# A change to a kernel

A Trainium2 kernel in Tile. Each change is traced through the code before it is run; then its result is given, and at the end why.

## The inputs

From the reference program:

~~~python
D_MODEL = 1024
BATCH = 1
SEQ = 1024
DEPTH = 1
N_MEM = 256
EPS = 1e-6
HEAD_DIM = 64
DIL_PATTERNS = ((128, 1), (512, 4), (2048, 16))
N_GROUPS = len(DIL_PATTERNS)
ATTN_SLOTS = 4
ATTN_HEADS = N_GROUPS * ATTN_SLOTS
ATTN_WIDTH = ATTN_HEADS * HEAD_DIM
ATTN_OUT = ATTN_SLOTS * HEAD_DIM
ROT_DIM = HEAD_DIM // 4
ROPE_THETA = 500000.0
CONV_WIDTH = 768
CONV_K = 3
MEM_HEADS = 4
MEM_HEAD_DIM = 128
MEM_WIDTH = MEM_HEADS * MEM_HEAD_DIM
N_BRANCH = 3
IN_SIZES = (ATTN_WIDTH, ATTN_WIDTH, ATTN_WIDTH, CONV_WIDTH, CONV_WIDTH, CONV_WIDTH,
            MEM_WIDTH, N_BRANCH * D_MODEL)
IN_COLS = sum(IN_SIZES)
IN_SPLITS = tuple(int(c) for c in np.cumsum(IN_SIZES)[:-1])
N_EXPERT_GROUPS = 4
EXPERTS_PER_GROUP = 8
N_EXPERTS = N_EXPERT_GROUPS * EXPERTS_PER_GROUP
TOP_K = 2
EXPERT_FF = 512
MOE_BLOCK = 256
kernel_name = 'hybrid_dilated_conv_mem_hmoe_block'
~~~

The reference program's inputs, by name, type and shape:

~~~text
x: float32 [1, 1024, 1024]
mem: float32 [1, 256, 1024]
positions: int32 [1, 1024]
g_mix: float32 [1, 1024]
g_mem: float32 [1, 1024]
w_in: float32 [1, 1024, 8192]
g_qn_attn: float32 [1, 64]
g_kn_attn: float32 [1, 64]
w_conv: float32 [1, 3, 768]
w_mem_kv: float32 [1, 1024, 1024]
g_qn_mem: float32 [1, 128]
g_kn_mem: float32 [1, 128]
w_proj_attn: float32 [1, 256, 1024]
w_proj_conv: float32 [1, 768, 1024]
w_proj_mem: float32 [1, 512, 1024]
w_out: float32 [1, 1024, 1024]
g_ffn: float32 [1, 1024]
w_router_group: float32 [1, 1024, 4]
b_router_group: float32 [1, 4]
w_router_expert: float32 [1, 1024, 32]
b_router_expert: float32 [1, 32]
w_gate: float32 [1, 32, 1024, 512]
w_up: float32 [1, 32, 1024, 512]
w_down: float32 [1, 32, 512, 1024]
~~~

## The kernel

This version passes the check below. Parts that the changes do not touch are left out, as marked.

~~~python
import math
from fractions import Fraction
from contextlib import ExitStack
import numpy as np
import concourse.bass as bass
import concourse.tile as tile
from concourse import mybir
from concourse.masks import make_identity
from concourse._compat import with_exitstack
F32 = mybir.dt.float32
F32R = mybir.dt.float32r
BF = mybir.dt.bfloat16
I32 = mybir.dt.int32
U32 = mybir.dt.uint32
AF = mybir.ActivationFunctionType
OP = mybir.AluOpType
AX = mybir.AxisListType
PSUM = bass.MemoryType.PSUM
DRAM = bass.MemoryType.DRAM
P = 128
S = 1024
D = 1024
NT = S // P
KT = D // P
EPS = 1e-6
NEG = -1e30
BIG = 1e6
HD = 64
# ... lines 29 to 35 left out
C_Q, C_K, C_V = 0, 768, 1536
# ... lines 37 to 39 left out
class WStream:
    def __init__(self, nc, raw, hl, raw_bufs, hl_bufs):
        self.nc, self.raw, self.hl = nc, raw, hl
# ... lines 43 to 45 left out
    def add(self, shape, loads):
        self.specs.append((shape, loads))
        return len(self.specs) - 1
    def _load(self):
# ... lines 50 to 52 left out
        t = self.raw.tile([P, 512], F32, name="wraw", tag="wraw")
# ... lines 54 to 60 left out
    def _split(self):
        i = self.n_split
        while self.n_raw <= i:
            self._load()
        r = self.raws.pop(i)
        n = r.shape[1]
        t = self.hl.tile([P, 2, 512], F32R, name="whl", tag="whl")
        self.nc.scalar.activation(t[:, 0, :n], r, AF.Copy)
# ... lines 69 to 71 left out
        while self.n_raw < min(len(self.specs), self.n_split + self.raw_bufs):
            self._load()
    def start(self):
        while self.n_raw < min(len(self.specs), self.raw_bufs):
            self._load()
    def get(self, i):
        while self.n_split <= i:
            assert self.n_split < self.n_done + self.hl_bufs
            self._split()
        return self.parts[i]
    def done(self, i):
        assert i == self.n_done
        self.n_done += 1
        self.parts.pop(i)
        self.pump()
    def pump(self, k=1):
        while k > 0 and self.n_split < min(len(self.specs), self.n_done + self.hl_bufs):
            self._split()
            k -= 1
class Emit:
# ... lines 92 to 95 left out
    def later(self, n, fn):
        self.q.append((self.t + n, len(self.q), fn))
    def _due(self, all_=False):
        while True:
            for k, (t, _, fn) in enumerate(self.q):
                if all_ or t <= self.t:
                    self.q.pop(k)
# ... lines 103 to 106 left out
    def unit(self, fn):
        fn()
        self.t += 1
        self._due()
        for h in self.hooks:
            h()
    def flush(self):
        while self.q:
# ... lines 115 to 117 left out
def tile_hybrid_block(ctx, tc, x, mem, positions, g_mix, g_mem, w_in, g_qn_attn, g_kn_attn,
# ... lines 119 to 134 left out
    m8 = ctx.enter_context(tc.tile_pool(name="m8", bufs=2))
# ... lines 136 to 140 left out
    hbuf = dram.tile([S, D], F32, name="hbuf")
    ybuf = dram.tile([2 * S, D], F32, name="ybuf")
    kv_d = dram.tile([P, 2 * D], F32, name="kv_d")
    E = Emit()
    def a8(name, dt=F32):
        return bigA.tile([P, 2, 1024], dt, name=name, tag="a8")
# ... lines 147 to 151 left out
        return tr.tile([P, 512], F32, name=name, tag="tr")
    def smb(name="smb"):
        return sm.tile([P, 512], F32, name=name, tag="sm")
    def st(shape, name, dt=F32, bufs=None):
# ... lines 156 to 161 stand in the diff
        y = st([P, n], f"rq_y{n}")
        nc.vector.tensor_scalar(y.bitcast(I32), a.bitcast(I32), -0.5, float(0x5F3759DF),
                                op0=OP.mult, op1=OP.add)
        t = st([P, n], f"rq_t{n}")
        for _ in range(3):
            nc.vector.scalar_tensor_tensor(t, y, -0.5, y, op0=OP.mult, op1=OP.mult)
            nc.vector.tensor_tensor(t, t, a, OP.mult)
            nc.vector.scalar_tensor_tensor(y, t, 1.5, y, op0=OP.add, op1=OP.mult)
        return y
    def mm3(ps, l, r, first, last):
        (lh, ll), (rh, rl) = l, r
        nc.tensor.matmul(ps, lhsT=lh, rhs=rh, start=first, stop=False)
        nc.tensor.matmul(ps, lhsT=lh, rhs=rl, start=False, stop=False)
        nc.tensor.matmul(ps, lhsT=ll, rhs=rh, start=False, stop=last)
    def split(hi, lo, src, g=None):
        if g is None:
            nc.scalar.activation(hi, src, AF.Copy)
            nc.vector.tensor_tensor(lo, src, hi.bitcast(F32), OP.subtract)
        else:
            nc.scalar.activation(hi, src, AF.Copy, scale=g)
# ... lines 182 to 188 left out
    wraw = dense.enter_context(tc.tile_pool(name="wrawp", bufs=5))
    whl = dense.enter_context(tc.tile_pool(name="whlp", bufs=8))
    ws = WStream(nc, wraw, whl, 5, 8)
    w_in_k = w_in.rearrange("(k p) c -> p k c", p=P)
# ... lines 193 to 205 stand in the diff
        for cb in range(4):
            gch = [blk(w_in_k, 2 * c, 2, C_GATE + b * 1024 + cb * 256, 256) for c in range(4)]
            pch = [blk(wpk, 2 * c, 2, cb * 256, 256) for c in range(nk // 2)]
            W["proj", b].append((gch, pch))
    def plan_conv():
        W["conv"] = []
        for j in range(6):
            W["conv"].append([ws.add([3, 128], [
                (0, 384, (3, 128),
                 w_in_k[:, kt, C_CONV:C_CONV + 2304].rearrange("p (s c) -> p s c", s=3)
                 [:, :, j * 128:(j + 1) * 128])]) for kt in range(KT)])
    def plan_wide(key, wk, c0):
# ... lines 218 to 226 stand in the diff
    W["proj0"] = [blk(w_pa_k, 0, 2, cb * 256, 256) for cb in range(4)]
    plan_conv()
    plan_proj(1, w_proj_conv, 6)
    plan_wide("qm", w_in_k, C_QM)
    plan_proj(2, w_proj_mem, 4)
    w_out_k = w_out.rearrange("(k p) c -> p k c", p=P)
    for h in range(2):
        plan_wide(("out", h), w_out_k, h * 512)
    MH = 128
    msc = MH ** -0.5
    hT = [r8.tile([P, 2, S], F32R, name=f"hT{k}", tag="r8") for k in range(6)]
# ... lines 238 to 251 stand in the diff
        nc.gpsimd.tensor_tensor(qn, qn, g_tile[:, None, :].to_broadcast([P, 4, MH]), OP.mult)
        return qn
    xt = [a8("xt") for _ in range(4)]
    xrow = [xt[i // 2][:, i % 2] for i in range(NT)]
# ... lines 256 to 261 left out
    at = ExitStack()
    atc = at.enter_context(tc.tile_pool(name="atc", bufs=1))
    atp = at.enter_context(tc.tile_pool(name="atp", bufs=2))
    t0s = ExitStack()
    t0 = t0s.enter_context(tc.tile_pool(name="t0", bufs=1))
    junk = t0.tile([P, D], BF, name="junk")
    def square(ss, i, r):
        nc.scalar.activation(junk, r, AF.Square, accum_out=ss[:, i:i + 1])
    ssx_ = [st([P, 4], "ssr4", bufs=2) for _ in range(2)]
    def x_square(half, i):
        square(ssx_[half], i, xrow[4 * half + i])
    def x_scale(half):
        y = rsqrt(ssx_[half], 4, 1.0 / D)
        for i in range(4):
            r = xrow[4 * half + i]
            if i % 2:
                nc.scalar.activation(r, r, AF.Copy, scale=y[:, i:i + 1])
# ... lines 279 to 288 left out
    def rope_tables():
        pi_ = t0.tile([P, NT], I32, name="posi")
# ... lines 291 to 295 left out
        for j in range(8):
            nc.gpsimd.tensor_scalar(ang[:, :, j], pf, float(inv[j]), None, op0=OP.mult)
        two_pi = Fraction(62831853071795864769252867665590057683943387987502, 10 ** 49)
        MAGIC = 1.5 * 2.0 ** 23
        def parts(unit, bits, n):
            c, rem = [], unit
            for _ in range(n):
                q = Fraction(2) ** (math.floor(math.log2(float(rem))) - bits + 1)
                v = int(rem / q) * q
                c.append(float(v))
# ... lines 306 to 312 left out
        def turns(n, a, unit):
            nc.gpsimd.tensor_scalar(n, a, float(1 / unit), MAGIC, op0=OP.mult, op1=OP.add)
# ... lines 315 to 334 left out
        def sines():
            nc.vector.tensor_scalar(tt, ang, -1.0, None, op0=OP.mult)
            nc.vector.tensor_tensor(tt, ang, tt, OP.max)
            hp = float(np.float32(math.pi / 2))
            nc.vector.tensor_scalar(tt, tt, -1.0, hp, op0=OP.mult, op1=OP.add)
            nc.vector.tensor_scalar(tt, tt, float(math.pi / 2 - hp), None, op0=OP.add)
# ... lines 341 to 348 left out
    mtmp = atc.tile([P, 256], F32, name="mtmp")
    par = atc.tile([P, 128], I32, name="par")
    gkm = atc.tile([P, MH], F32, name="gkm")
    zero = atc.tile([P, 256], F32, name="zero")
# ... lines 353 to 356 left out
    def att_consts():
        nc.gpsimd.iota(jp, pattern=[[1, 256]], base=0, channel_multiplier=-1,
                       allow_small_or_imprecise_dtypes=True)
        nc.vector.tensor_scalar(mtmp, jp, 0.0, None, op0=OP.is_ge)
        nc.vector.scalar_tensor_tensor(maskI, jp, 128.0, mtmp, op0=OP.is_le, op1=OP.mult)
        nc.vector.tensor_scalar(maskE[0:64], jp[0:64, :128], 0.0, None, op0=OP.is_ge)
        nc.vector.tensor_scalar(maskE[64:128], jp[64:128, :128], 0.0, None, op0=OP.is_le)
        nc.gpsimd.iota(par, pattern=[[1, 128]], base=128, channel_multiplier=-1)
        nc.vector.tensor_scalar(par, par, 1, None, op0=OP.bitwise_and)
        nc.vector.tensor_scalar(mask3, par, 0.0, None, op0=OP.is_equal)
        for m_ in (maskI, maskE, mask3):
            nc.vector.tensor_scalar(m_, m_, -1.0, -NEG, op0=OP.add, op1=OP.mult)
        nc.gpsimd.dma_start(gkm, bc_rows(g_kn_mem, MH))
# ... lines 370 to 375 stand in the diff
    qT, kT, vv, statg = {}, {}, {}, {}
    def qk_chain(g, t, ps):
        dil = DILS[g]
        sq = smb("sq")
        nc.scalar.activation(sq, ps, AF.Square)
        ss = st([P, 8], "ss8")
        nc.vector.tensor_reduce(ss, sq.rearrange("p (h d) -> p h d", d=HD), AX.X, OP.add)
        y = rsqrt(ss, 8, 1.0 / HD)
        qn = atp.tile([P, 8, HD], F32, name="qn", tag="qn", bufs=3)
        nc.vector.tensor_tensor(qn, ps.rearrange("p (h d) -> p h d", d=HD),
                                y[:, :, None].to_broadcast([P, 8, HD]), OP.mult)
        qv = qn.rearrange("p (s h) d -> p s h d", s=2)
        nc.gpsimd.tensor_tensor(qv, qv, gqk[:, :, None, :].to_broadcast([P, 2, 4, HD]), OP.mult)
        rot = qn[:, :, 0:ROT].rearrange("p h (s e) -> p h s e", s=2)
        rA = atp.tile([P, 8, 2, 8], F32, name="rA", tag="rA", bufs=1)
        rB = atp.tile([P, 8, 2, 8], F32, name="rB", tag="rB", bufs=1)
        for o_, c in ((rA, 0), (rB, 1)):
            for s in range(2):
                nc.gpsimd.tensor_tensor(o_[:, :, s], rot[:, :, s],
                                        cs[:, c, t][:, None, :].to_broadcast([P, 8, 8]), OP.mult)
# ... lines 396 to 401 stand in the diff
                nc.tensor.transpose(p[:, c * P:(c + 1) * P], qf[:, c * P:(c + 1) * P], ident)
            n = P // dil
            L = S // dil
            for c, dst in ((0, qT[g]), (1, kT[g])):
                for pr in range(2):
                    src = p[:, (2 * c + pr) * P:(2 * c + pr + 1) * P].rearrange(
                        "p (i r) -> p r i", r=dil)
                    d = dst[:, pr].rearrange("p (r i) -> p r i", r=dil)[:, :, t * n:(t + 1) * n]
                    if c == 0:
# ... lines 411 to 419 stand in the diff
                    ws.pump(2)
                    for kt in range(4):
                        x_piece(0, kt)
                        ws.pump(kt > 0)
                ps = bank()
                for kt in range(KT):
                    w = ws.get(W["qk", g][kt])
                    mm3(ps, hcols(kt, slice(t * P, (t + 1) * P)), (w[:, 0], w[:, 1]),
                        kt == 0, kt == KT - 1)
                    if t == NT - 1:
                        ws.done(W["qk", g][kt])
                    if (g, t) == (0, 0) and kt + 4 < KT:
                        x_piece(0, kt + 4)
                        x_square(1, kt)
                        ws.pump()
                    if g == 0 and t in (2, 3) and kt % 2:
                        x_piece(1, 4 * (t - 2) + kt // 2)
                if (g, t) == (0, 0):
                    x_scale(1)
                    sines()
                    nc.sync.dma_start(xm, mem.rearrange("(a p) d -> p a d", p=P))
                qk_chain(g, t, ps)
                ws.pump()
            return u
# ... lines 444 to 451 stand in the diff
                return h[:, T * P:(T + 1) * P]
            if dil == 4:
                return h.rearrange("p (i r) -> p r i", r=4)[:, T // 2, (T % 2) * P:(T % 2 + 1) * P]
# ... lines 455 to 460 stand in the diff
                    o = (kt % 2) * 256
                    mm3(ps, (vcols(kt, 0, T), vcols(kt, 1, T)),
                        (w[:, 0, o:o + 256], w[:, 1, o:o + 256]), kt == 0, kt == KT - 1)
                    if T == NT - 1 and kt % 2:
                        ws.done(W["v", g][kt // 2])
                nc.scalar.activation(v[:, T], ps, AF.Copy)
                ws.pump()
            return u
        return [unit(T) for T in range(NT)]
    memT, mrs = [], []
    def mem_rows(kp):
        if kp == 0:
            memT.extend([b8("memT", F32R), b8("memT", F32R)])
        p = trb()
        for b_ in range(2):
            for a in range(2):
                kt = 2 * kp + b_
                nc.tensor.transpose(p[:, (2 * b_ + a) * P:(2 * b_ + a + 1) * P],
                                    xm[:, a, kt * P:(kt + 1) * P], ident)
        for b_ in range(2):
            kt = 2 * kp + b_
            v_ = memT[kt // 4].rearrange("p s (k m) -> p s k m", k=4)
            split(v_[:, 0, kt % 4], v_[:, 1, kt % 4], p[:, b_ * 256:(b_ + 1) * 256],
                  gT[:, 1, kt:kt + 1])
        if kp == 3:
# ... lines 486 to 492 stand in the diff
            ps = bank()
            for kt in range(KT):
                w = ws.get(W[key][kt])
                v_ = memT[kt // 4].rearrange("p s (k m) -> p s k m", k=4)
                c = slice(m_ * P, (m_ + 1) * P)
                mm3(ps, (v_[:, 0, kt % 4, c], v_[:, 1, kt % 4, c]), (w[:, 0], w[:, 1]),
                    kt == 0, kt == KT - 1)
                if m_ == 1:
                    ws.done(W[key][kt])
            stg = atp.tile([P, 512], F32, name="stg", tag="stg", bufs=1)
            r = mrs[0][:, m_:m_ + 1]
            if key == "mv":
# ... lines 505 to 512 stand in the diff
                    nc.vector.tensor_copy(stg, p)
# ... lines 514 to 520 stand in the diff
    for i in range(4):
        x_square(0, i)
    x_scale(0)
    def softmax_unit(ps, nh, nk, mask, qt, h0, g):
        pt = atp.tile([P, 512], F32, name="pt", tag="pt", bufs=3)
        sg = statg[g]
        for h in range(nh):
            c = slice(h * nk, (h + 1) * nk)
            nc.vector.tensor_tensor_reduce(out=pt[:, c], in0=ps[h], in1=mask, scale=1.0,
                                           scalar=-3e38, op0=OP.add, op1=OP.max,
                                           accum_out=sg[:, qt, 0, h0 + h:h0 + h + 1])
        nb = st([P, 4], "nb")
        nc.vector.tensor_scalar(nb[:, :nh], sg[:, qt, 0, h0:h0 + nh], -0.125, None, op0=OP.mult)
        for h in range(nh):
            c = slice(h * nk, (h + 1) * nk)
            nc.scalar.activation(pt[:, c], pt[:, c], AF.Exp, bias=nb[:, h:h + 1], scale=0.125,
                                 accum_out=sg[:, qt, 1, h0 + h:h0 + h + 1])
        return pt
    def pT_of(pt):
# ... lines 540 to 542 left out
        r = atp.tile([P, 512], F32, name="pTs", tag="pTs")
        nc.scalar.activation(r, p, AF.Copy)
        return r
    def att_units(g):
        dil = DILS[g]
        L = S // dil
        units = []
        q, k = qT[g], kT[g]
        v = vv[g].rearrange("p a (t c) -> p (a t) c", c=256)
# ... lines 552 to 557 left out
        def interior(r, i0, kt0, qt, pr):
            t0_ = r * L + i0
            def u():
                ps = [bank()[:, :256] for _ in range(2)]
                for h in range(2):
                    nc.tensor.matmul(ps[h],
                                     lhsT=sel(q, 2 * pr + h)[:, t0_:t0_ + P],
                                     rhs=sel(k, 2 * pr + h)[:, kt0 * P:kt0 * P + 256],
                                     start=True, stop=True)
                pt = softmax_unit(ps, 2, 256, maskI, qt, 2 * pr, g)
                def pv():
                    r_ = pT_of(pt)
                    def fin():
                        po = smb("po")
                        for h in range(2):
                            for kb in range(2):
                                c = (2 * h + kb) * P
                                nc.tensor.matmul(
                                    po[h * 64:(h + 1) * 64, :P],
                                    lhsT=v[:, kt0 + kb, (2 * pr + h) * 64:(2 * pr + h + 1) * 64],
                                    rhs=r_[:, c:c + P], start=(kb == 0), stop=(kb == 1))
                        nc.vector.tensor_copy(ov[:, pr, r, i0:i0 + P], po[:, :P])
                    E.later(1, fin)
                E.later(2, pv)
            units.append(u)
        def edge(r, kt_hi, kt_lo, qt):
            base = r * L
            def u():
                ps = four()
                for h in range(4):
                    for s, (i0, kt_) in enumerate(((L - 64, kt_hi), (0, kt_lo))):
                        nc.tensor.matmul(ps[h][s * 64:(s + 1) * 64],
                                         lhsT=sel(q, h)[:, base + i0:base + i0 + 64],
                                         rhs=sel(k, h)[:, kt_ * P:(kt_ + 1) * P],
                                         start=True, stop=True)
                pt = softmax_unit(ps, 4, P, maskE, qt, 0, g)
                def pv():
                    r_ = pT_of(pt)
                    def fin():
                        po = smb("po")
                        for h in range(4):
                            for s, kt_ in enumerate((kt_hi, kt_lo)):
                                c = (h // 2) * P + s * 64
                                nc.tensor.matmul(
                                    po[(h % 2) * 64:(h % 2 + 1) * 64, c:c + 64],
                                    lhsT=v[:, kt_, h * 64:(h + 1) * 64],
                                    rhs=r_[:, h * P + s * 64:h * P + s * 64 + 64],
                                    start=True, stop=True)
                        pv_ = po[:, :256].rearrange("p (a c) -> p a c", a=2)
                        nc.vector.tensor_copy(ov[:, :, r, L - 64:L], pv_[:, :, :64])
                        nc.vector.tensor_copy(ov[:, :, r, 0:64], pv_[:, :, 64:])
                    E.later(1, fin)
                E.later(2, pv)
            units.append(u)
        def diag(T):
            def u():
                ps = four()
                for h in range(4):
                    nc.tensor.matmul(ps[h],
                                     lhsT=sel(q, h)[:, T * P:(T + 1) * P],
                                     rhs=sel(k, h)[:, T * P:(T + 1) * P], start=True, stop=True)
                pt = softmax_unit(ps, 4, P, mask3, T, 0, g)
                def pv():
                    r_ = pT_of(pt)
                    def fin():
                        po = smb("po")
                        for h in range(4):
                            nc.tensor.matmul(
                                po[(h % 2) * 64:(h % 2 + 1) * 64, (h // 2) * P:(h // 2 + 1) * P],
                                lhsT=v[:, T, h * 64:(h + 1) * 64], rhs=r_[:, h * P:(h + 1) * P],
                                start=True, stop=True)
                        nc.vector.tensor_copy(ov[:, :, T, :],
                                              po[:, :256].rearrange("p (a i) -> p a i", a=2))
                    E.later(1, fin)
                E.later(2, pv)
            units.append(u)
# ... lines 634 to 646 left out
        return units
    def put_stats(g):
# ... lines 649 to 654 left out
            q_.dma_start(sd[0:64], sg[64:128, 7])
        elif g == 1:
            v = sd.rearrange("(i r) c -> i r c", r=4)
            q_.dma_start(v[64:192], sg[:, 0:4])
            q_.dma_start(v[192:256], sg[0:64, 4:8])
# ... lines 660 to 680 stand in the diff
        sn = ftp.tile([P, NT, 3, 2, 4], F32, name="sn")
        nc.gpsimd.dma_start(sn.rearrange("p t g a h -> p t (g a h)"),
                            stat_d.rearrange("(t p) g c -> p t (g c)", p=P))
        mx = ftp.tile([P, NT, 4], F32, name="mx")
# ... lines 685 to 690 left out
        mb = mx[:, :, None, :].to_broadcast([P, NT, 3, 4])
# ... lines 692 to 694 left out
        nc.scalar.activation(ee, ee, AF.Exp, scale=0.125)
# ... lines 696 to 701 left out
    def combine(ftp, ee, sel, oT1):
        fT = ftp.tile([12, S], F32, name="fT")
        for hf in range(2):
# ... lines 705 to 708 left out
            nc.scalar.activation(fT[:, hf * 512:(hf + 1) * 512], p[:12], AF.Copy)
        for pr in range(2):
            oT[pr] = b8("oT0", F32R) if pr == 0 else oT1
            for hf in range(2):
                def u(pr=pr, hf=hf):
                    o = slice(hf * 512, (hf + 1) * 512)
                    for g in range(3):
                        ps = bank()
                        nc.tensor.matmul(ps, lhsT=sel[:, 2 * g + pr].rearrange("p a c -> p (a c)"),
                                         rhs=fT[:, o], start=True, stop=True)
                        nc.vector.tensor_tensor(og[g][:, pr, o], og[g][:, pr, o], ps, OP.mult)
                        if g:
                            nc.gpsimd.tensor_tensor(og[0][:, pr, o], og[0][:, pr, o],
                                                    og[g][:, pr, o], OP.add)
                    split(oT[pr][:, 0, o], oT[pr][:, 1, o], og[0][:, pr, o])
                E.later(1 + 2 * pr + hf, u)
    merged = []
    def gate_steps(chunks, jj, o, last, cuts=()):
        pg = bank()
        for kt in range(KT):
            w = ws.get(chunks[kt // 2])
            c = (kt % 2) * 256 + jj * P
            mm3(pg, (w[:, 0, c:c + P], w[:, 1, c:c + P]), hcols(kt, o), kt == 0, kt == KT - 1)
            if last and kt % 2:
# ... lines 733 to 735 left out
        yield pg
    def gate_mm(*a):
        return next(gate_steps(*a))
    def proj_mm(chunks, nk, zT, jj, o, last):
        pp = bank()
        for kt in range(nk):
            w = ws.get(chunks[kt // 2])
            c = (kt % 2) * 256 + jj * P
            mm3(pp, (w[:, 0, c:c + P], w[:, 1, c:c + P]), (zT[kt][:, 0, o], zT[kt][:, 1, o]),
                kt == 0, kt == nk - 1)
            if last and kt % 2:
                ws.done(chunks[kt // 2])
# ... lines 748 to 759 stand in the diff
        def u():
            pp = proj_mm([W["proj0"][cb]], 2, oT, jj, o, last)
            m_ = merged[cb][:, jj, o]
            nc.vector.tensor_tensor(m_, pp, m_, OP.mult)
            ws.pump()
        E.unit(u)
    def project(b, nk, zT, tp_, mid=None, gates={}):
        for cb in range(4):
            gch, pch = W["proj", b][cb]
            for jj, hf, o, last in halves:
                def u(jj=jj, hf=hf, o=o, last=last, cb=cb, gch=gch, pch=pch):
                    pg = gates.pop((cb, jj, hf), None) or gate_mm(gch, jj, o, last)
                    sg = tp_.tile([P, 512], F32, name="sg", tag="sg")
                    nc.scalar.activation(sg, pg, AF.Sigmoid)
                    if mid and last and cb == 3:
                        mid()
                    pp = proj_mm(pch, nk, zT, jj, o, last)
                    m_ = merged[cb][:, jj, o]
                    nc.vector.tensor_tensor(sg, pp, sg, OP.mult)
                    nc.gpsimd.tensor_tensor(m_, m_, sg, OP.add)
# ... lines 780 to 788 stand in the diff
    with tc.tile_pool(name="oT1p", bufs=1) as o1p:
        oT1 = o1p.tile([P, 2, S], F32R, name="oT1")
        with tc.tile_pool(name="ftp", bufs=1) as ftp:
            ee, sel = group_weights(ftp)
            for g_ in gate_units[6:10]:
                E.unit(gate0(*g_))
            combine(ftp, ee, sel, oT1)
            for g_ in gate_units[10:]:
                E.unit(gate0(*g_))
            assert not E.q
        for g_ in gate_units:
            proj0(*g_)
    with tc.tile_pool(name="zp", bufs=1) as zp:
        zT = [b8(f"zT{j}", F32R) for j in range(4)]
        zT += [zp.tile([P, 2, S], F32R, name=f"zT{j}", tag=f"zT{j}") for j in range(4, 6)]
        with tc.tile_pool(name="cvp", bufs=1) as cv:
# ... lines 805 to 807 left out
            for j in range(6):
                cxs = {}
                def cpart(s, hf, j=j):
                    ps = bank()
                    o = slice(hf * 512, (hf + 1) * 512)
                    for kt in range(KT):
                        w = ws.get(W["conv"][j][kt])
# ... lines 815 to 817 left out
                        if s == 1 and hf == 1:
                            ws.done(W["conv"][j][kt])
                    if s == 0:
                        cxs[hf] = cv.tile([P, 512], F32, name="cx", tag="cx", bufs=2)
                        nc.scalar.activation(cxs[hf], ps, AF.Copy)
# ... lines 823 to 825 left out
                    else:
                        y = cv.tile([P, 512], F32, name="yc", tag="cx", bufs=2)
                        nc.scalar.activation(y, up[:, hf * 512:hf * 512 + 512], AF.Copy,
                                             scale=wc[:, j, 0:1])
# ... lines 830 to 836 left out
                for s in (0, 2, 1):
                    for hf in range(2):
                        E.unit(lambda s=s, hf=hf: cpart(s, hf))
        with tc.tile_pool(name="pjc", bufs=2) as pj:
# ... lines 841 to 845 left out
    kvs = mp.tile([P, 2 * D], F32, name="kvs")
    nc.gpsimd.dma_start(kvs, kv_d)
    kmT = kvs[:, 0:D].rearrange("p (h m) -> p h m", h=4)
    vm = kvs[:, D:2 * D].rearrange("p (k c) -> p k c", k=2)
    gqm = mp.tile([P, MH], F32, name="gqm")
    nc.gpsimd.dma_start(gqm, bc_rows(g_qn_mem, MH))
# ... lines 852 to 855 left out
    def mem_q(t):
        ps = bank()
        for kt in range(KT):
            w = ws.get(W["qm"][kt])
            mm3(ps, hcols(kt, slice(t * P, (t + 1) * P)), (w[:, 0], w[:, 1]), kt == 0, kt == KT - 1)
            if t == NT - 1:
                ws.done(W["qm"][kt])
# ... lines 863 to 866 left out
    def mem_qT(t):
        qn = mq.pop(t)
        p = trb()
        for h in range(4):
            nc.tensor.transpose(p[:, h * P:(h + 1) * P], qn[:, h], ident)
        qm = mpt.tile([P, 4, P], F32, name="qm", tag="qm", bufs=1)
        nc.scalar.activation(qm, p.rearrange("p (h m) -> p h m", h=4), AF.Copy)
        return qm
    def mem_s(t, qm):
        sps, nbs = [], []
        for hp in range(2):
# ... lines 878 to 881 left out
            nb = st([P, 2], "mnb")
            nc.vector.tensor_reduce(nb, ps.rearrange("p (h m) -> p h m", h=2), AX.X, OP.max)
            nc.vector.tensor_scalar(nb, nb, -msc, None, op0=OP.mult)
            sps.append(ps)
            nbs.append(nb)
        def softmax():
            dns = []
            for hp in range(2):
                pt = mpt.tile([P, 512], F32, name="mpP", tag="mpP", bufs=4)
                dn = st([P, 2], "mdn")
                for h in range(2):
                    c = slice(h * 256, (h + 1) * 256)
                    nc.scalar.activation(pt[:, c], sps[hp][:, c], AF.Exp, bias=nbs[hp][:, h:h + 1],
                                         scale=msc, accum_out=dn[:, h:h + 1])
                mP[t, hp] = pt
                dns.append(dn)
            for hp in range(2):
                nc.vector.reciprocal(dns[hp], dns[hp])
                pv_ = mP[t, hp].rearrange("p (h m) -> p h m", h=2)
                nc.gpsimd.tensor_tensor(pv_, pv_, dns[hp][:, :, None].to_broadcast([P, 2, 256]),
                                        OP.mult)
        return softmax
    def mem_pT(t, hp):
        pt = mP.pop((t, hp))
# ... lines 906 to 909 left out
        nc.scalar.activation(r_, p, AF.Copy)
# ... lines 911 to 924 left out
    def mem_fill(i):
        jj, hf, o, last = halves[i]
        for pg in gate_steps(W["proj", 2][0][0], jj, o, last, CUTS):
            yield
        mgates[0, jj, hf] = pg
    carry = []
    for t in range(NT + 3):
        def u(t=t):
            q = mem_q(t) if t < NT else mem_fill(t - NT)
            a, b = t - 2, t - 3
            next(q)
            qm = mem_qT(a) if 0 <= a < NT else None
            if carry:
                mem_pv(*carry.pop())
            if t == NT + 2:
                r_ = mem_pT(b, 0)
            next(q)
            soft = mem_s(a, qm) if qm is not None else None
            next(q)
            if 0 <= b and t < NT + 2:
                r_ = mem_pT(b, 0)
            if soft:
                soft()
            next(q)
            if b >= 0:
                mem_pv(b, 0, r_)
                carry.append((b, 1, mem_pT(b, 1)))
            for _ in q:
                pass
            if t < NT:
                mq[t] = head_norm(mpt, mq[t], gqm, 2)
            ws.pump()
        E.unit(u)
    mem_pv(*carry.pop())
    mps.close()
    def msplit(t):
        m_ = m8.tile([P, 2, KT, P], F32R, name="mt", tag="m8")
        for cb in range(4):
            c = slice(2 * cb, 2 * cb + 2)
            split(m_[:, 0, c], m_[:, 1, c], merged[cb][:, :, t * P:(t + 1) * P])
        return m_
# ... lines 966 to 977 left out
    xe = [post.tile([P, D], F32, name=f"xe{i}") for i in range(2)]
    wts = post.tile([P, 2, NT], F32, name="wts")
    pos = post.tile([P, NT, NE], F32, name="pos")
    toti = post.tile([P, 1], I32, name="toti")
    nx = post.tile([P, NE], F32, name="nx")
    idx = post.tile([P, NE], I32, name="idx")
    yrow = post.tile([P, NE], I32, name="yrow")
# ... lines 985 to 990 left out
    gffn = op_.tile([P, D], F32, name="gffn")
    def router_loads():
# ... lines 993 to 997 left out
        nc.gpsimd.dma_start(gffn, bc_rows(g_ffn, D))
    def router_consts():
        nc.gpsimd.tensor_tensor(wr, wr, gfT[:, :, None].to_broadcast([P, KT, 36]), OP.mult)
# ... lines 1001 to 1013 left out
        nc.gpsimd.tensor_copy(aux[:, :, 0], pcol.to_broadcast([P, NT]))
        nc.gpsimd.tensor_scalar(aux[:, :, 1], iot[:, :NT], -64.0, None, op0=OP.add)
        nc.gpsimd.tensor_scalar(prio, iot[:, 0:4], -1.0, 4.0, op0=OP.mult, op1=OP.add)
    E.later(4, router_loads)
    E.later(6, router_consts)
# ... lines 1019 to 1022 left out
    class XStream:
# ... lines 1024 to 1027 left out
        def add(self, kind, src):
            self.specs.append((kind, src))
# ... lines 1030 to 1034 left out
        def load(self, queue=nc.sync):
            kind, src = self.specs[self.n_raw]
            pool, tag = (r8, "r8") if kind == "gu" else (bigA, "a8")
# ... lines 1038 to 1041 left out
        def ahead(self):
            while self.n_raw < min(len(self.specs), self.n_rel + self.n_ahead):
                self.load()
        def piece(self, i):
            while self.n_raw <= i:
                self.load()
            return self.raws[i]
        def release(self, i):
            self.raws.pop(i)
            self.n_rel += 1
            self.ahead()
        def split(self, eng=None):
# ... lines 1054 to 1056 left out
            nc.scalar.activation(t[:, 0], src, AF.Copy)
# ... lines 1058 to 1062 left out
        def get(self, i):
            while self.n_split <= i:
                self.split()
            return self.parts[i]
        def done(self, i):
            assert i == self.n_done
            self.n_done += 1
            self.parts.pop(i)
            for _ in range(2):
# ... lines 1072 to 1090 left out
    class Routing:
        def __init__(self, pool):
            T = lambda name, sh, dt=F32: pool.tile(sh, dt, name=name)
# ... lines 1094 to 1101 left out
        def top2(self, a, b):
# ... lines 1103 to 1106 left out
            nc.vector.tensor_tensor(l_, l_, rsx[:, a:b, None].to_broadcast(bl), OP.mult)
            nc.vector.tensor_tensor(l_, l_, br[:, None, :].to_broadcast(bl), OP.add)
            nc.vector.tensor_reduce(gmx, l_[:, :, 0:4], AX.X, OP.max)
            nc.vector.tensor_tensor(oh, l_[:, :, 0:4], gmx[:, :, None].to_broadcast(b4), OP.is_ge)
            nc.vector.tensor_tensor(oh, oh, prio[:, None, :].to_broadcast(b4), OP.mult)
            gp = st([P, n], f"gp{n}", bufs=1)
            nc.vector.tensor_reduce(gp, oh, AX.X, OP.max)
            nc.vector.tensor_tensor(oh, oh, gp[:, :, None].to_broadcast(b4), OP.is_equal)
            nc.vector.tensor_scalar(oh, oh, -2.0 * NEG, NEG, op0=OP.mult, op1=OP.add)
            nc.vector.tensor_tensor(em, l_[:, :, 4:36].rearrange("p t (g e) -> p t g e", g=4),
                                    oh[:, :, :, None].to_broadcast(b48), OP.min)
# ... lines 1118 to 1124 left out
            for c in range(2):
                nc.vector.tensor_tensor(self.M[:, c, a:b], iot[:, None, :NE].to_broadcast([P, n, NE]),
                                        self.idf[:, a:b, c][:, :, None].to_broadcast([P, n, NE]),
                                        OP.is_equal)
            nc.vector.tensor_tensor(self.M[:, 0, a:b], self.M[:, 0, a:b], self.M[:, 1, a:b], OP.add)
        def ranks(self):
# ... lines 1131 to 1135 left out
            for i in range(NT - 1):
                nc.tensor.matmul(rk[:, i + 1:], lhsT=ones,
                                 rhs=M[:, 0, i][:, None, :].to_broadcast([P, NT - 1 - i, NE]),
# ... lines 1139 to 1141 left out
        def rest(self):
            T = lambda name, sh: st(sh, name, bufs=1)
# ... lines 1144 to 1148 left out
            nc.vector.tensor_tensor(gd, lg[:, :, 0:4], self.gmx[:, :, None].to_broadcast([P, NT, 4]),
                                    OP.subtract)
            nc.scalar.activation(self.ge, gd, AF.Exp)
            nc.vector.memset(nx, 0.0)
            for m_ in range(1, S // CAP):
                nc.vector.scalar_tensor_tensor(nx, pc[:, :NE], float(CAP * m_), nx, op0=OP.is_gt,
                                               op1=OP.add)
            tot = T("tot", [P, 1])
            nc.vector.tensor_reduce(tot, nx, AX.X, OP.add)
            nc.vector.tensor_copy(toti, tot)
            pg = T("pg", [P, NT])
            nc.vector.tensor_reduce(pg, self.ge, AX.X, OP.add)
            nc.vector.reciprocal(pg, pg)
            e2 = T("e2", [P, NT])
            nc.vector.tensor_tensor(e2, self.m8[:, :, 1], self.m8[:, :, 0], OP.subtract)
            nc.scalar.activation(e2, e2, AF.Exp)
# ... lines 1165 to 1167 left out
            nc.vector.tensor_tensor(wts[:, 0], pg, rs, OP.mult)
# ... lines 1169 to 1179 left out
    def slot_rows(pool, e, engs):
        RT[e] = []
        for i in range(NT):
            R = pool.tile([P, P], BF, name="R", tag="R", bufs=8)
            engs[i % len(engs)].tensor_scalar(R, iob, pos[:, i, e:e + 1], None, op0=OP.is_equal)
            RT[e].append(R)
    def pick_weight(w, c, flag):
        s2 = st([P, 2], "pw2", bufs=1)
        nc.vector.tensor_tensor(s2, c[:, 5:7], c[:, 7:9], OP.add)
        nc.vector.tensor_tensor(s2, s2, c[:, 3:5], OP.add)
        nf = st([P, 1], "pwn", bufs=1)
# ... lines 1191 to 1193 left out
    def slots(e):
# ... lines 1195 to 1197 left out
        for i, R in enumerate(RT.pop(e)):
            nc.tensor.matmul(v[:, :n], lhsT=R, rhs=aux[:, i, :n], start=False, stop=(i == NT - 1))
        es = slice(e, e + 1)
        c = st([P, 9], "slc", bufs=1)
        nc.vector.tensor_copy(c[:, :n], v[:, :n])
        nc.vector.scalar_tensor_tensor(idx[:, es], c[:, 1:2], float(P), c[:, 0:1], op0=OP.mult,
                                       op1=OP.add)
        t1 = st([P, 1], "sl1", bufs=1)
        t2 = st([P, 1], "sl2", bufs=1)
        nc.vector.scalar_tensor_tensor(t1, c[:, 1:2], float(P), c[:, 0:1], op0=OP.mult, op1=OP.add)
        nc.vector.tensor_tensor(t2, c[:, 2:3], iot[:, es], OP.not_equal)
        if e in LAST:
            rel = st([P, NT], "rel", bufs=2)
            nc.vector.tensor_scalar(rel, iot[:, :NT], -float(P), 1.0, op0=OP.mult, op1=OP.add)
            nc.vector.tensor_scalar(rel, rel, t1[:, 0:1], None, op0=OP.add)
            w = st([P, 1], "lw", bufs=2)
# ... lines 1214 to 1216 left out
        nc.vector.scalar_tensor_tensor(yrow[:, es], t2, float(S), t1, op0=OP.mult, op1=OP.add)
# ... lines 1218 to 1225 left out
    x1 = [b8("x1") for _ in range(4)]
    for i in range(4):
        nc.sync.dma_start(x1[i], x[2 * i * P:2 * (i + 1) * P].rearrange("(a p) d -> p a d", p=P))
    def scale_rows(t, y):
        h2 = H2.pop(t)
        nc.scalar.activation(h2, h2, AF.Copy, scale=y)
        nc.scalar.dma_start(hbuf[t * P:(t + 1) * P], h2)
    H2 = {}
    def tail(t, hf):
        xr = x1[t // 2][:, t % 2]
        o = slice(hf * 512, (hf + 1) * 512)
        last = late.get("tile")
        sq = smb("sq")
        nc.scalar.activation(sq, xr[:, o], AF.Square, accum_out=ssx[:, t, hf:hf + 1])
        if hf == 1:
            if t == NT - 1:
                H2[t] = m8.tile([P, 2, 1024], F32, name="late", tag="m8")[:, 0]
            elif t == NT - 2:
                H2[t] = last[:, 0]
            else:
                H2[t] = op_.tile([P, D], F32, name="h2", tag="h2", bufs=2)
            nc.gpsimd.tensor_tensor(H2[t], xr, gffn, OP.mult)
        def norm(t0_):
            n = t + 1 - t0_
            ss = st([P, n], f"ss{n}")
            nc.vector.tensor_tensor(ss, ssx[:, t0_:t + 1, 0], ssx[:, t0_:t + 1, 1], OP.add)
            y = rsqrt(ss, n, 1.0 / D)
            nc.vector.tensor_copy(rsx[:, t0_:t + 1], y)
            def scale():
                for i in range(n):
                    scale_rows(t0_ + i, y[:, i:i + 1])
            return scale
        def tp():
            if (hf, t) == (1, NT - 1):
                xT = last[:, 1, 0:512]
# ... lines 1261 to 1266 left out
            nc.scalar.activation(xT, p, AF.Copy)
# ... lines 1268 to 1277 left out
        return norm, tp
    route = Routing(post)
    late = {}
    for hf in range(2):
        for t in range(NT):
            def u(t=t, hf=hf):
# ... lines 1284 to 1286 left out
                m_ = mts.pop((hf, t))
                ps = bank()
                for kt in range(KT):
                    w = ws.get(W["out", hf][kt])
# ... lines 1291 to 1328 left out
    for _ in range(2):
# ... lines 1330 to 1340 left out
    for _ in range(XHL - 2):
# ... lines 1342 to 1354 left out
        ps = bank()
# ... lines 1356 to 1367 left out
        ps = proj_e(0, e, (lambda: actT_e(e - 1)) if e else None)
# ... lines 1369 to 1371 left out
        ps = proj_e(1, e)
# ... lines 1373 to 1385 left out
        ps = [bank(), bank()]
# ... lines 1387 to 1471 left out
    def overflow():
        ov = ExitStack()
        op_ = ov.enter_context(tc.tile_pool(name="ovf", bufs=1))
        T = lambda name, sh, dt=F32: op_.tile(sh, dt, name=name)
# ... lines 1476 to 1594 left out
def kernel(**inputs):
# ... lines 1596 to 1600 left out
    for name in _INS:
        a = np.ascontiguousarray(inputs[name])
        arrays[f"in_{name}_dram"] = a
        args.append(nc.dram_tensor(f"in_{name}_dram", a.shape, mybir.dt.from_np(a.dtype),
                                   kind="ExternalInput").ap())
    for i, (shape, dtype) in enumerate(_OUTS):
        dt = mybir.dt.from_np(np.dtype(dtype))
        args.append(nc.dram_tensor(f"out_{i}_dram", shape, dt, kind="ExternalOutput").ap())
# ... lines 1609 to 1612 left out
~~~

## The check

Each version is built for the chip and then run in the instruction-level simulator with its race detector on. The run must end, and the outputs must be finite and agree with the reference within bounds. A version can fail by a data race, a semaphore race, a deadlock, NaN or inf, wrong values, a read of memory that it has not written, or a refusal by the build. The simulator fills memory that was never written with NaN and refuses most reads of bytes that still belong to an earlier tile. Tile gives a tile its slot at its first write; tiles of one tag take their slots in the order in which the code first writes them, while other ready work may be reordered; a deadlock over slots is found when the kernel is built.

## Change 1, to the kernel above

~~~diff
--- before.py
+++ after.py
@@ -156,6 +156,17 @@
         return small.tile(shape, dt, name=name, tag=name, **({"bufs": bufs} if bufs else {}))
     def bc_rows(ap, n):
         return bass.AP(tensor=ap.tensor, offset=ap.offset, ap=[[0, P], [1, n]])
+    def rsqrt_pool(ss, n, inv_d):
+        a, y, t = (st([P, n], f"rp_{c}{n}", bufs=1) for c in "ayt")
+        nc.gpsimd.tensor_scalar(a, ss, inv_d, EPS, op0=OP.mult, op1=OP.add)
+        nc.gpsimd.tensor_scalar(y.bitcast(I32), a.bitcast(I32), -0.5, float(0x5F3759DF),
+                                op0=OP.mult, op1=OP.add)
+        for _ in range(3):
+            nc.gpsimd.tensor_tensor(t, y, y, OP.mult)
+            nc.gpsimd.tensor_tensor(t, t, a, OP.mult)
+            nc.gpsimd.tensor_scalar(t, t, -0.5, 1.5, op0=OP.mult, op1=OP.add)
+            nc.gpsimd.tensor_tensor(y, y, t, OP.mult)
+        return y
     def rsqrt(ss, n, inv_d):
         a = st([P, n], f"rq_a{n}")
         nc.vector.tensor_scalar(a, ss, inv_d, EPS, op0=OP.mult, op1=OP.add)
@@ -193,13 +204,12 @@
     def blk(wk, k0, nk, c0, ncol):
         return ws.add([nk, ncol], [(0, nk * ncol, (nk, ncol), wk[:, k0:k0 + nk, c0:c0 + ncol])])
     W = {}
-    def plan_qkv(g):
+    def plan_qk(g):
         W["qk", g] = []
         for kt in range(KT):
             W["qk", g].append(ws.add([2, 256], [
                 (0, 256, (256,), w_in_k[:, kt, C_Q + g * 256:C_Q + (g + 1) * 256]),
                 (256, 512, (256,), w_in_k[:, kt, C_K + g * 256:C_K + (g + 1) * 256])]))
-        W["v", g] = [blk(w_in_k, 2 * c, 2, C_V + g * 256, 256) for c in range(4)]
     def plan_proj(b, wp, nk):
         wpk = wp.rearrange("(k p) c -> p k c", p=P)
         W["proj", b] = []
@@ -218,9 +228,11 @@
         W[key] = [blk(wk, kt, 1, c0, 512) for kt in range(KT)]
     w_kv_k = w_mem_kv.rearrange("(k p) c -> p k c", p=P)
     for g in range(3):
-        plan_qkv(g)
-        if g < 2:
-            plan_wide("mk" if g == 0 else "mv", w_kv_k, g * 512)
+        plan_qk(g)
+        if g:
+            plan_wide(("mk", "mv")[g - 1], w_kv_k, (g - 1) * 512)
+        for v_ in ((0, 1), (2,), ())[g]:
+            W["v", v_] = [blk(w_in_k, 2 * c, 2, C_V + v_ * 256, 256) for c in range(4)]
     W["gate0"] = [[blk(w_in_k, 2 * c, 2, C_GATE + cb * 256, 256) for c in range(4)]
                   for cb in range(4)]
     w_pa_k = w_proj_attn.rearrange("(k p) c -> p k c", p=P)
@@ -238,14 +250,12 @@
     hT += [m8.tile([P, 2, S], F32R, name=f"hT{k}", tag="m8") for k in range(6, 8)]
     def hcols(kt, sl):
         return hT[kt][:, 0, sl], hT[kt][:, 1, sl]
-    def head_norm(pool, ps, g_tile, bufs, r=None):
+    def head_norm(pool, ps, g_tile, bufs):
         sq = smb("sq")
-        nc.scalar.activation(sq, ps, AF.Square, **({} if r is None else {"scale": r}))
+        nc.scalar.activation(sq, ps, AF.Square)
         ss = st([P, 4], "ss4")
         nc.vector.tensor_reduce(ss, sq.rearrange("p (h d) -> p h d", d=MH), AX.X, OP.add)
         y = rsqrt(ss, 4, 1.0 / MH)
-        if r is not None:
-            nc.vector.tensor_scalar(y, y, r, None, op0=OP.mult)
         qn = pool.tile([P, 4, MH], F32, name="mqn", tag="mqn", bufs=bufs)
         nc.vector.tensor_tensor(qn, ps.rearrange("p (h d) -> p h d", d=MH),
                                 y[:, :, None].to_broadcast([P, 4, MH]), OP.mult)
@@ -370,6 +380,7 @@
         for kk in range(3):
             nc.gpsimd.dma_start(wc[:, :, kk], w_conv[0, kk].rearrange("(j p) -> p j", p=P))
         nc.gpsimd.memset(zero, 0.0)
+        nc.scalar.activation(mtmp[:, 0:1], zero[:, 0:1], AF.Exp)
         for i in range(2 * S // P):
             nc.sync.dma_start(ybuf[i * P:(i + 1) * P].rearrange("p (a c) -> p a c", a=4),
                               zero[:, None, :].to_broadcast([P, 4, 256]))
@@ -396,6 +407,8 @@
         nc.gpsimd.tensor_tensor(rot[:, :, 0], rA[:, :, 0], rB[:, :, 1], OP.subtract)
         nc.gpsimd.tensor_tensor(rot[:, :, 1], rA[:, :, 1], rB[:, :, 0], OP.add)
         def tp():
+            if t == 0:
+                qT[g], kT[g] = a8("qT"), a8("kT")
             p = trb()
             qf = qn.rearrange("p h d -> p (h d)")
             for c in range(4):
@@ -411,9 +424,9 @@
                         nc.scalar.activation(d, src, AF.Copy)
                     else:
                         nc.vector.tensor_copy(d, src)
-        E.later({NT - 2: 4, NT - 1: 6}.get(t, 3), tp)
+        lag = {NT - 2: 4, NT - 1: 6} if g == 0 else {NT - 2: 2, NT - 1: 2}
+        E.later(4 if t == 0 else lag.get(t, 3), tp)
     def qk_units(g):
-        qT[g], kT[g] = a8("qT"), a8("kT")
         def unit(t):
             def u():
                 if (g, t) == (0, 0):
@@ -444,8 +457,6 @@
         return [unit(t) for t in range(NT)]
     def v_units(g):
         dil = DILS[g]
-        vv[g] = a8("vv")
-        v = vv[g].rearrange("p a (t c) -> p (a t) c", c=256)
         def vcols(kt, part, T):
             h = hT[kt][:, part]
             if dil == 1:
@@ -455,6 +466,9 @@
             return h.rearrange("p (i r) -> p r i", r=8)[:, T, :]
         def unit(T):
             def u():
+                if T == 0:
+                    vv[g] = a8("vv")
+                v = vv[g].rearrange("p a (t c) -> p (a t) c", c=256)
                 ps = bank()[:, :256]
                 for kt in range(KT):
                     w = ws.get(W["v", g][kt // 2])
@@ -486,7 +500,7 @@
             ss = st([P, 2], "ssr2", bufs=1)
             for a in range(2):
                 square(ss, a, xm[:, a])
-            mrs.append(rsqrt(ss, 2, 1.0 / D))
+            mrs.append(rsqrt_pool(ss, 2, 1.0 / D))
             t0s.close()
     def mem_kv(key, m_):
         def u():
@@ -505,8 +519,17 @@
                 nc.scalar.activation(stg, ps, AF.Copy, scale=r)
                 nc.gpsimd.dma_start(kv_d[:, D + m_ * 512:D + (m_ + 1) * 512], stg)
             else:
-                qn = head_norm(atp, ps, gkm, 1, r)
+                qn = atp.tile([P, 4, MH], F32, name="mkn", tag="mkn", bufs=2)
+                nc.scalar.activation(qn.rearrange("p h d -> p (h d)"), ps, AF.Copy, scale=r)
+                sq = stg.rearrange("p (h d) -> p h d", d=MH)
+                nc.gpsimd.tensor_tensor(sq, qn, qn, OP.mult)
+                ss = st([P, 4], "ssm4")
+                nc.vector.tensor_reduce(ss, sq, AX.X, OP.add)
+                y = rsqrt_pool(ss, 4, 1.0 / MH)
+                nc.gpsimd.tensor_tensor(qn, qn, y[:, :, None].to_broadcast([P, 4, MH]), OP.mult)
+                nc.gpsimd.tensor_tensor(qn, qn, gkm[:, None, :].to_broadcast([P, 4, MH]), OP.mult)
                 def tp():
+                    stg = atp.tile([P, 512], F32, name="stg", tag="stg", bufs=1)
                     p = trb()
                     for h in range(4):
                         nc.tensor.transpose(p[:, h * P:(h + 1) * P], qn[:, h], ident)
@@ -514,7 +537,7 @@
                     nc.gpsimd.dma_start(
                         kv_d[:, 0:D].rearrange("p (h m) -> p h m", h=4)[:, :, m_ * P:(m_ + 1) * P],
                         stg.rearrange("p (h m) -> p h m", h=4))
-                E.later(2, tp)
+                E.later(6, tp)
             ws.pump()
         return u
     sines = rope_tables()
@@ -660,21 +683,20 @@
             q_.dma_start(v[0:64], sg[64:128, 4:8])
         else:
             q_.dma_start(sd.rearrange("(i t) c -> i t c", t=8), sg)
-    def att_group(g, fillers):
+    def att_group(g, before, fillers, at):
         statg[g] = st([P, NT, 2, 4], "statg", bufs=2)
         for u in qk_units(g):
             E.unit(u)
-        for i, u in enumerate(v_units(g)):
+        for u in before:
             E.unit(u)
-            if g == 0 and i == 0:
-                att_consts()
-            if g == 0 and 1 < i < 6:
-                mem_rows(i - 2)
         units = att_units(g)
         for i, u in enumerate(units):
+            while at and at[0] == i:
+                E.unit(fillers.pop(0))
+                at.pop(0)
             E.unit(u)
-            if i in (1, len(units) - 1):
-                E.unit(fillers.pop(0))
+        for u in fillers:
+            E.unit(u)
         E.later(4, lambda: put_stats(g))
     oT = {}
     def group_weights(ftp):
@@ -748,12 +770,17 @@
         return pp
     halves = [(jj, hf, slice(hf * 512, (hf + 1) * 512), jj == 1 and hf == 1)
               for jj in range(2) for hf in range(2)]
-    def gate0(cb, jj, hf, o, last):
+    def gate0(cb, jj, hf, o, last, raw=False):
         def u():
             if len(merged) <= cb:
                 merged.append(a8("merged"))
             pg = gate_mm(W["gate0"][cb], jj, o, last)
-            nc.scalar.activation(merged[cb][:, jj, o], pg, AF.Sigmoid)
+            m_ = merged[cb][:, jj, o]
+            if raw:
+                nc.scalar.activation(m_, pg, AF.Copy)
+                E.later(12, lambda: nc.scalar.activation(m_, m_, AF.Sigmoid))
+            else:
+                nc.scalar.activation(m_, pg, AF.Sigmoid)
             ws.pump()
         return u
     def proj0(cb, jj, hf, o, last):
@@ -780,9 +807,19 @@
                     ws.pump()
                 E.unit(u)
     gate_units = [(cb,) + h for cb in range(4) for h in halves]
-    att_group(0, [mem_kv("mk", 0), mem_kv("mk", 1)])
-    att_group(1, [mem_kv("mv", 0), mem_kv("mv", 1)])
-    att_group(2, [gate0(*g_) for g_ in gate_units[:2]])
+    def first_v(i, u):
+        def f():
+            u()
+            if i == 1:
+                att_consts()
+            if 2 < i < 7:
+                mem_rows(i - 3)
+        return f
+    att_group(0, [first_v(i, u) for i, u in enumerate(v_units(0))], v_units(1),
+              [1, 2, 4, 6, 8, 10, 12, 14])
+    att_group(1, [mem_kv("mk", 0), mem_kv("mk", 1)], v_units(2), [0, 1, 2, 4, 6, 7, 9, 11])
+    att_group(2, [mem_kv("mv", 0), mem_kv("mv", 1)],
+              [gate0(*g_, raw=True) for g_ in gate_units[:2]], [0, 2])
     for g_ in gate_units[2:6]:
         E.unit(gate0(*g_))
     at.close()
~~~

### Trace

1. The diff in order.
- `rsqrt_pool`: new `small` tags `rp_a/y/t{n}`, one buffer each, on Pool.
- `plan_qk` and the planning loop: weight stream order becomes qk0, v0, v1, qk1, mk, v2, qk2, mv.
- `head_norm` loses `r`.
- `att_consts` gains an Exp into `mtmp[:, 0:1]`.
- `qT`/`kT` are created in `tp` at t = 0; the `tp` lags change (4 for t = 0; 2 for t = 6, 7 when g > 0).
- `vv[g]` is created in the T = 0 unit.
- `mem_rows` uses `rsqrt_pool`.
- The `mk` branch works on SBUF with tag `mkn` (two buffers), uses `stg` as square scratch, and runs its `tp` 6 units later.
- `att_group` takes `before`, `fillers`, `at`.
- `gate0(raw=True)` copies, with Sigmoid 12 units later.
- `first_v` shifts `att_consts` and `mem_rows` by one unit.

2. Does stream use still match stream order, given `assert i == self.n_done`? Group 0 runs the qk units, then v0 in `before`, then v1 as fillers: qk0, v0, v1. Group 1 runs qk1, `mk`, v2. Group 2 runs qk2, `mv`, then gates. That is the plan exactly. `ws.get` needs fewer than 8 blocks ahead; qk and mk hold 8 at most and v holds 4, and no two keys are interleaved with each other. Closed.

3. Do all fillers run, and in time? Group 0 has L = 1024. Seven interior positions by two pairs and one edge give 15 units, if the unprinted loop covers each query once; the last index in `at`, 14, is reached. Group 1: 4 × 2 + 4 = 12, last index 11. Any remainder is caught by `for u in fillers: E.unit(u)`, so the count matters little. `att_group`'s parameter `at` shadows the ExitStack only locally; `at.close()` still sees the stack.

4. Are `qT[g]`, `kT[g]` defined before use? With group start T, `tp(0)` is due at T+4; `tp(1)`, queued at T+1 with lag 3, is also due at T+4. `tp(0)` was appended earlier and `_due` enumerates from the front, so it creates the tiles first. For g > 0, `tp(5)` and `tp(6)` are due at T+8 and `tp(7)` at T+9; the two mem units occupy T+8 and T+9, so attention starts at T+10 with every column written. For g = 0, `tp(7)` is due at T+13 and attention starts at T+16. `att_units(g)` is called after `before`, when `qT[g]` and `vv[g]` exist. Closed.

5. Does lag 4 overrun `qn` with `bufs=3`? Units 0 to 3 write qn(0) to qn(3), and `tp(0)` is emitted only after unit 3. So qn(3)'s first write stands in the code before the transposes that free qn(0). Is that a cycle? The transposes in `tp(0)` need qn(0), `ident` and a `tr` slot. Earlier `tr` tiles are those of `x_piece`, `mem_rows`, earlier `tp` calls and older attention units, none of which needs qn(3). The copies out need `qT`/`kT` slots, which hang on `xt` (g = 0) or on old attention tiles. The `x_piece` calls of t = 2 and 3 are emitted before `tp(0)` and do not need qn(3) either. The Vector write of qn(3) is therefore not ready while the transposes of `tp(0)`, which are on another engine and do not queue behind it, are. It costs a stall, not a cycle.

6. Tag `a8`, whose buffer count is left out. Group 0 attention holds qT0, kT0, vv0, vv1; group 1 holds qT1, kT1, vv1, vv2; group 2 holds qT2, kT2, vv2, merged[0]. Four `xt` already coexist, and four `merged` later. Where `og` is allocated is left out. If it is in `a8`, group 2 peaks at 7 with og0 to og2, equal to four merged plus three og. The last `fin` of a group is due three units after its unit, and the next `tp(0)` four units after its own, so the old `vv` readers are emitted before `qT` takes a slot. No cyclic demand appears.

7. The `mk` branch. May Pool touch these operands? The Trainium skill's PSUM page says GpSimd cannot access PSUM. `ps` is read only by the ScalarE Copy; `qn`, `stg`, `ss`, `y`, `gkm` are in SBUF. Arithmetic: qn = ps·r, squares summed, y = rsqrt(mean + EPS), qn·y·g. The former code squared ps·r and multiplied y by r, so the value is the same.
`stg` has one buffer: first writes go mk0, mk1, `tp0`, `tp1`, in code order. Each scratch is freed by its reduce and each output by its DMA. The inner `stg` is local to `tp`. `mkn` has two buffers for the two tiles live until `tp`, due well inside group 1.

8. `rsqrt_pool` numerically: y·y·a, then −0.5t + 1.5, then the product; three Newton trips from the bit guess. The int32 step computes in fp32, as the GPSIMD page gives for the ordinary elementwise path, enough for a seed. With n = 4, mk0's y is last read in its own unit, so one buffer rotates. With n = 2 it is called once and `mrs` keeps y with no later claimant. Tile supplies waits between these consecutive Pool operations.

9. The added Exp reads `zero[:, 0:1]` just after its memset and writes `mtmp`, whose earlier reader built `maskI`; Tile tracks that order. `mem_rows` 0 to 3 runs after v units 3 to 6, `att_consts` after unit 1, both before attention. `t0s.close()` still follows the last `square`.

10. Gates: gate 0 at T, gate 1 at T+3, the last diag at T+9, gates 2 to 5 at T+10 to T+13. The Sigmoids fall due at T+12 and T+15, before `proj0` and before `assert not E.q`. `put_stats(2)`, queued at T+10, runs at T+14, before `at.close()`.

11. Space: `mkn` takes 4 KiB where `mqn` took 2 KiB in `atp`, plus a few small tags. The total cannot be formed.

12. No fault is established. The riskiest new access is qn(3)'s write ahead of `tp(0)`; it is closed by `tp`'s `nc.tensor.transpose(p[...], qf[...], ident)` depending on nothing behind that write. Residual risk lies in slots or space. The forecast is a pass.

Verdict before the run: it passes the check (chance of passing: 81 in 100).

### Result

The version passed the check.

## Why change 1 passed

A near version deadlocked:

~~~text
DeadlockException: Deadlock detected!
Tile stg_2599 (needed by I-2602, InstTensorTensor from kernel.py::525) is waiting for a slot of tag 'stg' (without tag= or offset=, a tile's tag is its name) of pool 'atp' (bufs=1); all of that tag's slots are held by stg_2493.
Tile wraw_3122 (needed by I-3123, InstDMACopy from kernel.py::58) is waiting for a slot of tag 'wraw' (without tag= or offset=, a tile's tag is its name) of pool 'wrawp' (bufs=5); all of that tag's slots are held by wraw_2561, wraw_2570, wraw_2579, wraw_2588, wraw_2597.
If the tiles on a line above must be live at the same time, raise bufs= for their tag or give some of them another tag.
[cut]
~~~

From that version to this one:

~~~diff
--- before.py
+++ after.py
@@ -530,4 +530,5 @@
                 nc.gpsimd.tensor_tensor(qn, qn, gkm[:, None, :].to_broadcast([P, 4, MH]), OP.mult)
                 def tp():
+                    stg = atp.tile([P, 512], F32, name="stg", tag="stg", bufs=1)
                     p = trb()
                     for h in range(4):
~~~

The place most easily broken is tag `stg`, which has `bufs=1` and now serves twice in the `mk` branch: as square scratch (`sq = stg.rearrange(...)`) and, six units later through `E.later(6, tp)`, as the staging tile for `kv_d`. The added line `stg = atp.tile([P, 512], F32, name="stg", tag="stg", bufs=1)` inside `tp` makes the second use a new tile. The scratch is then last read by `nc.vector.tensor_reduce(ss, sq, AX.X, OP.add)`, and its slot is free for the second `mk` unit.

The near version lacks that line, so `tp` writes the outer tile. The first unit's scratch stays held until its delayed `tp` has sent it out, while the second unit's `nc.gpsimd.tensor_tensor(sq, qn, qn, OP.mult)` comes earlier in the code and needs the slot. The message says this: `stg_2599` waits and `stg_2493` holds the slot. The stalled `wraw` load is likely downstream; the message is cut and does not print the links from it back to the first `tp`. The deciding rule comes from the code and the message: a tile keeps its slot until its last access. The build stopped, so no program reached a chip.

The trace in hindsight. Step 7 decided it: it listed the first writes as "mk0, mk1, `tp0`, `tp1`", freed each scratch by its reduce and noted that the inner `stg` is local to `tp`. The near version's deadlock shows that this local tile carries the result. Step 12 named `qn(3)` as the riskiest access, though the run points to `stg`; the pass settles that the `qn` order with three buffers builds. Steps 3 and 6 rested on left-out lines (the unit loop, the `a8` buffer count and the place of `og`), and step 11 left the space total open; the pass settles slots and space.

To carry over. When a callback delayed past the next unit writes a tile of a one-buffer tag, check whether it allocates its own tile or captures the outer one, since a captured tile holds the only slot that the next unit needs first.
